# A change to a kernel

A Trainium2 kernel in raw Bass. Each change is traced through the code before it is run; then its result is given, and at the end why.

## The inputs

From the reference program:

~~~python
D_MODEL = 1024
BATCH = 1
SEQ = 256
DEPTH = 2
DEC_BATCH = 8
DEC_SEQ = 4
PAST_LEN = 1024
PAGE_SIZE = 128
HEAD_DIM = 64
ROT_DIM = HEAD_DIM // 4
ROPE_THETA = 500000.0
NORM_EPS = 1e-6
SCALE = HEAD_DIM ** -0.5
NEG_INF = -1e30
TINY = 1e-30
FORCE = 1e9
DIL_PATTERNS = ((128, 1), (512, 4), (2048, 16))
N_DIL = len(DIL_PATTERNS)
A_HEADS = 8
A_KV = 2
A_REP = A_HEADS // A_KV
A_WIDTH = A_HEADS * HEAD_DIM
A_QBLOCK = 128
B_WIDTH = D_MODEL // 2
CONV_W = 3
C_HEADS = 8
C_KV = 2
C_REP = C_HEADS // C_KV
C_WIDTH = C_HEADS * HEAD_DIM
CMP_LEN = 32
CMP_STRIDE = 16
CMP_HIDDEN = 2 * HEAD_DIM
SLC_BLOCK = 64
SLC_TOP = 16
WIN_C = 512
BAND = 128
C_QBLOCK = 64
N_NSA_ROWS = 4
N_BRANCH = 3
IN_NAMES = tuple(n for n, _ in IN_SPLITS)
IN_OFFSETS = tuple(int(v) for v in np.cumsum([w for _, w in IN_SPLITS])[:-1])
N_IN = sum(w for _, w in IN_SPLITS)
kernel_name = 'hybrid_dilated_conv_nsa_decoder_step'
~~~

The reference program's inputs, by name, type and shape:

~~~text
x_prompt: float32 [1, 256, 1024]
x_sample: float32 [8, 4, 1024]
cache_dil1_kv: float32 [2, 8, 128, 2, 2, 64]
cache_dil4_kv: float32 [2, 8, 512, 2, 2, 64]
cache_dil16_kv: float32 [2, 8, 1024, 2, 2, 64]
cache_win_kv: float32 [2, 8, 512, 2, 2, 64]
state_conv: float32 [2, 8, 2, 512]
cache_nsa_kv: float32 [2, 80, 128, 4, 2, 64]
page_table: int32 [8, 8]
norm_g: float32 [2, 1024]
w_in: float32 [2, 1024, 9752]
conv_w: float32 [2, 3, 512]
cmp_pe_k: float32 [2, 32, 64]
cmp_pe_v: float32 [2, 32, 64]
cmp_wk1: float32 [2, 2048, 128]
cmp_wk2: float32 [2, 128, 64]
cmp_wv1: float32 [2, 2048, 128]
cmp_wv2: float32 [2, 128, 64]
w_up_a: float32 [2, 512, 1024]
w_up_b: float32 [2, 512, 1024]
w_up_c: float32 [2, 512, 1024]
w_out: float32 [2, 1024, 1024]
final_norm_g: float32 [1024]
~~~

## The kernel

This version passes the check below. Parts that the changes do not touch are left out, as marked.

~~~python
import concourse.bass as bass
from concourse import mybir
import collections
import numpy as np
FP32 = mybir.dt.float32
BF16 = mybir.dt.bfloat16
I32 = mybir.dt.int32
R32 = mybir.dt.float32r
ALU = mybir.AluOpType
ACT = mybir.ActivationFunctionType
AX = mybir.AxisListType
P = 128
D_MODEL = 1024
KT = D_MODEL // P
DEPTH = 2
SEQ = 256
REQ = 8
NEW = 4
NS = REQ * NEW
T = SEQ + NS
# ... lines 21 to 27 left out
HD = 64
HALF_ROT = 8
THETA = 500000.0
KV = 2
REP = 4
HEADS = KV * REP
# ... lines 34 to 36 left out
WIDTH = 512
WT = WIDTH // P
# ... lines 39 to 48 left out
RB = REQ // HB
PARTS = (P, P, NS)
TOK0 = (0, P, 2 * P)
G_TOK = 7
KEYED = ("d1", "d4", "d16", "win", "slc")
NK = len(KEYED)
VW = NK * P
# ... lines 56 to 67 stand in the diff
S_WNEW = S_WIN + WIN
S_SNEW = S_WNEW + NS
# ... lines 70 to 75 left out
    at, out = 0, {}
# ... lines 77 to 81 left out
    layer = 0
def of_layer(key, layer):
    return (Now.layer if layer is None else layer, key)
class Signal:
    def __init__(self, nc, name, keys, by=1):
        self.sem, self.by, self.name = nc.alloc_semaphore(name), by, name
        self.place = {k: i + 1 for i, k in enumerate(keys)}
        assert len(self.place) == len(keys), name
        self.raised = 0
    def inc(self, key, layer=None):
        self.raised += 1
        assert self.place[of_layer(key, layer)] == self.raised, (self.name, key)
        return self.sem, self.by
    def at(self, key, layer=None):
        return self.sem, self.by * self.place[of_layer(key, layer)]
# ... lines 97 to 104 left out
        self.slot, self.nth, self.fills, self.last = {}, {}, {}, {}
# ... lines 106 to 114 left out
    def buf(self, key, layer=None):
        return self.slot[of_layer(key, layer)]
    def fill(self, key, layer=None):
        return self.full[self.buf(key, layer)], self.by
    def is_full(self, key, layer=None):
        return self.full[self.buf(key, layer)], self.by * self.fills[of_layer(key, layer)]
    def release(self, key):
        k = of_layer(key, None)
        assert k not in self.released, k
        self.released.add(k)
        return self.free[self.slot[k]], 1
    def is_free(self, key):
        return self.free[self.buf(key)], self.nth[of_layer(key, None)] - 1
    def is_used(self, key, layer=None):
        return self.free[self.buf(key, layer)], self.nth[of_layer(key, layer)]
    def before(self, key):
        return self.last[of_layer(key, None)]
def wait(eng, sem_value):
    if sem_value[1] > 0:
# ... lines 134 to 140 stand in the diff
    if br == "C":
        return [("slc", "win")]
# ... lines 143 to 151 left out
def steps(layer):
# ... lines 153 to 159 left out
    for i in range(len(TILES)):
        out.append(("proj", i))
        if i < 12:
# ... lines 163 to 197 stand in the diff
        step = [("feat",) + feats.pop(0)]
        return step + (splits(("feat", (n + 2) // 4), (n + 2) % 4) if n + 2 < len(FEATS) else []) + \
# ... lines 200 to 204 left out
    for i, u in enumerate(units):
# ... lines 206 to 219 left out
        if i >= 1:
            out.append(("pturn", units[i - 1], 0))
        if i % 2:
# ... lines 223 to 228 stand in the diff
    out += [("sscore", 0, "d4"), ("pv", units[-2])] + part(0, 0, 1, 0) + \
           [("sscore", 0, "mix"), ("cturn", 1), ("pturn", units[-1], 0)] + part(0, 0, 1, 1) + \
# ... lines 231 to 272 left out
def start(layer, i):
# ... lines 274 to 292 stand in the diff
    LAYERS = range(DEPTH)
# ... lines 294 to 296 left out
    of = lambda *kinds: [s for s in STEPS if s[0] in kinds]
    all_of = lambda *kinds: [(layer, s) for layer, s in ALL if s[0] in kinds]
    layered = lambda keys: [(layer, k) for layer in LAYERS for k in keys]
    place, row_end = {}, [0]
    def sb(name, shape, dt=FP32):
        place[name] = row_end[0]
        n = int(np.prod(shape[1:])) * (2 if dt == BF16 else 4)
        row_end[0] += -(-n // 32) * 32
        return nc.alloc_sbuf_tensor_at(name, shape, dt, offset=SBUF_BASE + place[name])
    def rounded(name, shape, tail="_r"):
# ... lines 307 to 309 left out
    ones = sb("ones", [P, P])
    ident = sb("ident", [P, P])
    identb = sb("identb", [P, P], BF16)
    masks = sb("masks", [P, NMASK], BF16)
    rot_c = sb("rot_c", [P, T])
    rot_s = sb("rot_s", [P, T])
# ... lines 316 to 327 left out
    xnT = sb("xnT", [P, KT, T])
    sb("xnT_high", [P, KT, T])
    xnT_high, xnT_low = rounded("xnT_high", [P, KT, T]), rounded("xnT", [P, KT, T])
# ... lines 331 to 333 left out
    kvp = sb("kvp", [P, 4608])
    v_prompt = kvp[:, 0:2 * VW].rearrange("p (t n) -> p t n", t=2)
    v_new = kvp[0:NS, 3072:3072 + VW]
    raw_cmp = kvp[:, 3072 + VW:3072 + VW + 2 * T].rearrange("p (k n) -> p k n", k=2)
# ... lines 338 to 344 left out
    g_hid, g_hidp, g_hidt = [old[:, 2820 + 64 * i:2820 + 64 * i + 2 * KV * NCP] for i in range(3)]
# ... lines 346 to 352 stand in the diff
    qTC = sb("qTC", [P, REP, SEQ])
# ... lines 354 to 362 left out
    short = sb("short", [P, 3072])
    prob = short[:, :].rearrange("p (s g n) -> p s g n", s=2, g=KV)
    srow = short[:, 0:S_ALL]
    PT = sb("PT", [P, 2, 768])
    swapped = PT[:, :, :].rearrange("p s n -> p (s n)")[:, 0:REP * T].rearrange("p (r n) -> p r n", r=REP)
    short_r, PT_r = rounded("short", [P, 3072]), rounded("PT", [P, WT, T])
    oT_high = [short_r[:, WT * T * i:WT * T * (i + 1)].rearrange("p (k n) -> p k n", k=WT) for i in range(2)] + \
        [PT_r[:, :, :]]
# ... lines 371 to 378 stand in the diff
    qTC_high = rounded("qTC", [P, 1024], "_high")
    m_low = [long_r[:, ft, :] for ft in range(KT)]
    m_high = [long_r[:, KT + ft, :] for ft in range(6)] + [qTC_r[:, i, :] for i in range(2)]
    big_r = [rounded(f"big{i}", [P, 4096]) for i in range(3)]
# ... lines 383 to 388 stand in the diff
    ustate = sb("ustate", [P, WT, 2 + REQ * 2])
# ... lines 390 to 392 left out
    prod = sb("prod", [P, T])
# ... lines 394 to 399 left out
    def col(at, n=1):
        return small[:, at:at + n]
    rn, eps = col(0, 3), col(3)
# ... lines 403 to 413 left out
    least, which, hitv, dropv = col(173), col(174), col(176, 16), col(192, 16)
    slcx = col(208, 3)
    sgt = sb("sgt", [P, HB, 3, HEADS])
    ps = [nc.alloc_psum_tensor(f"bank{i}", [P, 512], FP32) for i in range(8)]
    pj_keys = []
    tr_keys, sc_keys, o_keys, pt_keys = [], [], [], []
    for layer, s in ALL:
# ... lines 421 to 423 left out
        if k in ("gates", "ghid"):
# ... lines 425 to 431 stand in the diff
        if k == "score":
# ... lines 433 to 441 left out
    PJ = Ring(nc, "proj_bank", pj_keys, 2)
    TR = Ring(nc, "turn_bank", tr_keys, 2)
# ... lines 444 to 446 left out
    pj = lambda k: ps[PJ.buf(k)]
    tr = lambda k: ps[2 + TR.buf(k)]
# ... lines 449 to 480 left out
        sooner = [(z, j) for z in range(layer + 1) for j in (loads if z < layer else loads[0:loads.index(k)])]
# ... lines 482 to 516 left out
    sig = lambda name, keys, by=1: Signal(nc, name, layered(keys), by)
    layer_in = sig("layer_in", ["all"], 16 * 5)
# ... lines 519 to 527 stand in the diff
    xn_split = sig("xn_split", range(KT))
# ... lines 529 to 535 stand in the diff
    maxed = sig("max_ready", UNITS)
# ... lines 537 to 545 left out
    kc_done = sig("kc_roped", ["p", 0, 1])
# ... lines 547 to 551 left out
    b_ready = sig("mixer_b_ready", list(range(WT)))
# ... lines 553 to 562 stand in the diff
    tanhs = [s for s in STEPS if s[0] == "gate" or (s[0] == "feat" and s[1][0] == "z")]
# ... lines 564 to 568 left out
        before = tanhs[i - 4]
# ... lines 570 to 579 left out
        before = PTR.before(key)
        return pt_used(*before) if before else (None, 0)
    def big_used(layer, key):
        kind = key[0]
# ... lines 584 to 595 left out
        kind, which, hb = key
# ... lines 597 to 610 left out
    CONSTS = [(rot_c[:, :], a["rot_c"]), (rot_s[:, :], a["rot_s"]), (ident[:, :], a["ident"])]
    LATE = [(page_no[:, :], a["page_table"]), (identb[:, :], a["identb"]), (masks[:, :], a["masks"]),
            (blk_c[:, :], a["blk_c"]), (blk_s[:, :], a["blk_s"]), (overlap[:, :], a["overlap"]), (group_sum[:, :], a["group_sum"]),
            (same_q[:, :], a["same_q"]), (pick[:, :, :], a["pick"]), (row_head[:, :], a["row_head"]),
            (row_kv[:, :], a["row_kv"]), (row_some[:, :], a["row_some"]), (n_pads[:, :], a["n_pads"]), (number[:, :], a["number"])]
    def page_numbers(queue, z):
        queue.wait_ge(late_in, 16 * len(LATE))
        return [{i: queue.value_load(page_no[0:1, hb * RB * PAGES + i:hb * RB * PAGES + i + 1], min_val=0,
                                     max_val=NPH - 1) for i in page_share(("cmp", 1 - z, hb), z)}
                for hb in range(HB)]
    def load_pages(queue, key, z, numbers, requests=range(RB)):
        kind, which, hb = key
# ... lines 623 to 630 left out
        for i in page_share(key, z):
            b, g = divmod(i, PAGES)
            if b in requests:
                src = a["pool"][Now.layer, bass.ds(numbers[hb][i], 1), :, which + 2 * (kind == "slc"), :]
                queue.dma_start(pgb(key)[:, b, g, :], src.rearrange("a p n -> (a p) n")).then_inc(*PG[z].fill(key))
# ... lines 636 to 647 stand in the diff
                copies = [(n, b) for n in ("dil1", "dil4", "dil16", "win") for b in range(REQ)]
                def copy_cache(name, b):
                    old, new = a["cache_" + name], o["kept_" + name]
                    n = old.shape[2]
                    src = old[layer, b, NEW:n, :].rearrange("n c -> (n c)").rearrange("(s e) -> s e", s=16)
                    dst = new[layer, b, 0:n - NEW, :].rearrange("n c -> (n c)").rearrange("(s e) -> s e", s=16)
                    sp.dma_start(dst, src).then_inc(copied, 16)
                for key in loads:
# ... lines 656 to 673 left out
                    elif key == ("gate", 0, 2):
                        sp.wait_ge(*pages_used(layer, ("slc", 0, 1)))
                    for user in place_used_by(layer, key):
                        sp.wait_ge(*big_used(*user))
                    if key == ("tok", 0):
                        for dst, src in ((w_gc[:, :, :], a["w_gc"][layer]), (conv_w[:, :, :], a["conv_w"][layer]),
                                         (ustart[:, :, :, :], a["conv_state"][layer]), (w2[:, :, :], a["w2"][layer]),
# ... lines 681 to 688 stand in the diff
                        dst, src = buf[:, :], a["w_tok"][layer, key[1]]
                    elif kind == "feat":
                        dst, src = buf[:, :], a["w_feat"][layer, key[1]]
                    elif kind == "kA":
                        dst, src = buf[:, 0:RB * 896], a["k_a"][layer, key[1]]
# ... lines 694 to 713 left out
            for i in range(KT // 2):
                sp.wait_ge(y_ready, i + 1)
                sp.dma_start(o["y"][:, 2 * i:2 * i + 2, :], xnT[:, 2 * i:2 * i + 2, :]).then_inc(y_out, 16)
            sp.wait_ge(copied, 16 * DEPTH * len(copies))
# ... lines 718 to 726 stand in the diff
            n_stores, n_new = 0, 0
# ... lines 728 to 741 stand in the diff
# ... lines 742 to 766 left out
        def _(pe):
            mm = nc.tensor.matmul
            def precise(out, lhs, rhs, n, weights, quarter, ready=None):
                pe.wait_ge(*split_done.at(("split", weights, quarter)))
                for c in range(n):
                    if ready:
                        pe.wait_ge(*ready(c))
                    (lh, ll), (rh, rl) = lhs(c), rhs(c)
                    for i, (l, r) in enumerate(((lh, rh), (lh, rl), (ll, rh))):
                        last = mm(out, l, r, start=(c == 0 and i == 0), stop=(c == n - 1 and i == 2))
                return last
# ... lines 778 to 780 left out
            def transposes(key, parts):
                wait(pe, TR.is_free(key))
                for i, (out, in_) in enumerate(parts):
                    n = in_.shape[0]
                    last = nc.tensor.transpose(out, in_, ident[0:n, 0:n])
                last.then_inc(*TR.fill(key))
            for layer, s in ALL:
# ... lines 788 to 818 stand in the diff
                                      part[:, 2 * j + c, :].bitcast(FP32), start=(n == 0), stop=(n == 3),
                                      skip_group_check=True)
                    last.then_inc(*PJ.fill(s))
                elif k == "gct":
                    pe.wait_ge(*PJ.is_used(("gc",)))
                    if layer == 0:
                        pe.wait_ge(late_in, 16 * len(LATE))
                    wait(pe, TR.is_free(s))
                    for tt in range(3):
                        last = mm(tr(s)[0:PARTS[tt], 32 * tt:32 * tt + 24], gcT[:, TOK0[tt]:TOK0[tt] + PARTS[tt]],
                                  group_sum[:, :], start=True, stop=True, skip_group_check=True)
# ... lines 830 to 843 stand in the diff
                    item = ("feat", i // 4)
                    wait(pe, PJ.is_free(s))
                    q4 = i % 4
                    wh, wl = parts_of(item, q4)
                    precise(pj(s)[:, 0:T], lambda c: (wh[:, c, :], wl[:, c, :]),
                            lambda c: (xnT_high[:, c, :], xnT_low[:, c, :]), KT, item, q4).then_inc(*PJ.fill(s))
                elif k == "score":
                    _, u, j = s
# ... lines 852 to 858 stand in the diff
# ... lines 859 to 1125 left out
                elif k == "down":
                    _, nh, q4 = s
                    wait(pe, PJ.is_free(s))
                    wh, wl = parts_of(("down", nh), q4)
                    precise(pj(s)[:, 0:T], lambda c: (wh[:, c, :], wl[:, c, :]),
                            lambda c: (m_high[c], m_low[c]), KT, ("down", nh), q4,
                            lambda c: merged.at((c // 4, 2, c % 4))).then_inc(*PJ.fill(s))
# ... lines 1133 to 1192 stand in the diff
# ... lines 1193 to 1315 left out
                elif k == "cmpt":
                    act.wait_ge(*TR.is_full(s))
                    f(PTc[s[1]][:, :], tr(s)[0:64, 0:P], ACT.Copy).then_inc(*TR.release(s))
                elif k == "gate":
                    act.wait_ge(*PJ.is_full(s))
                    act.wait_ge(*tanh_free(s))
                    f(tanh[:, tanh_slot[s], :], pj(s)[:, 0:T], ACT.Tanh, scale=0.5).then_inc(*PJ.release(s))
# ... lines 1323 to 1333 stand in the diff
                ins.then_inc(dchain, 1)
                dve.wait_ge(dchain, n_link[0])
            def split(high, low, full):
# ... lines 1337 to 1346 stand in the diff
                return part, turned
# ... lines 1348 to 1352 left out
            for layer, s in ALL:
                Now.layer = layer
                k = s[0]
                if k == "start" and layer < DEPTH:
                    i = s[1]
                    dve.wait_ge(*x_rounded.at(s))
# ... lines 1359 to 1380 stand in the diff
                        .then_inc(*normed.inc(s))
                elif k == "nlow":
                    i = s[1]
                    dve.wait_ge(*norm_rounded.at(("norm", i)))
                    v.tensor_tensor(xnT_low[:, i, :], xnT[:, i, :], xnT_high[:, i, :].bitcast(FP32), ALU.subtract)\
# ... lines 1386 to 1392 stand in the diff
                    h_part, l_part, full = high_part(item, q), *(split_part(z, item, q) for z in (low(item), bigb(item)))
# ... lines 1394 to 1398 left out
                elif k == "osplit":
                    i = s[1]
                    dve.wait_ge(*o_rounded.at(i))
# ... lines 1402 to 1431 stand in the diff
                    dve.wait_ge(*layer_in.at("all"))
                    for kv in range(KV):
                        last = v.tensor_copy(cT[:, :, kv, P:P + 16], pe_c[:, :, :])
                        for par in range(2):
                            pairs = raw_cmp[HD * kv:HD * (kv + 1), :, 0:SEQ].rearrange("p k (n z) -> p k n z", z=2)
# ... lines 1437 to 1482 left out
                        v.scalar_tensor_tensor(oT[0 if kind == "za" else 2][:, kt, :], tn, 1.0, pj(s)[:, 0:T],
                                               ALU.add, ALU.mult).then_inc(*PJ.release(s))
# ... lines 1485 to 1587 left out
                        .then_inc(*hid_done.inc(s))
# ... lines 1589 to 1595 stand in the diff
                    cos, sin = (z[:, 0:min(n, 64)].unsqueeze(1).to_broadcast([P, max(n // 64, 1), min(n, 64)])
# ... lines 1597 to 1747 left out
        cos, sin = np.cos(ang).astype(f), np.sin(ang).astype(f)
# ... lines 1749 to 1796 left out
    at, total = mask_at()
# ... lines 1798 to 1810 left out
def layouts(x_prompt, x_sample, cache_dil1_kv, cache_dil4_kv, cache_dil16_kv, cache_win_kv, state_conv, cache_nsa_kv,
            page_table, norm_g, w_in, conv_w, cmp_pe_k, cmp_pe_v, cmp_wk1, cmp_wk2, cmp_wv1, cmp_wv2, w_up_a, w_up_b,
            w_up_c, w_out, final_norm_g):
    A = {}
    D = DEPTH
    x = np.concatenate([x_prompt.reshape(SEQ, D_MODEL), x_sample.reshape(NS, D_MODEL)])
    A["x"] = x.reshape(T, KT, P).transpose(2, 1, 0)
    at, cols = 0, {}
# ... lines 1819 to 1865 left out
    raw = cache_nsa_kv[:, :, :, 0:2].reshape(D, nph, 8, 8, 2, 2, KV, HD).transpose(0, 1, 4, 7, 5, 3, 6, 2)
    raw = raw.reshape(D, nph, P, 2, P)
# ... lines 1868 to 1899 left out
    raw = by_token(r["raw_rows"])
# ... lines 1901 to 1906 left out
        new = z[:, SEQ:].reshape(DEPTH, REQ, NEW, 2, KV, HD)
# ... lines 1908 to 1914 left out
~~~

## The check

Each version is built for the chip and then run in the instruction-level simulator with its race detector on. The run must end, and the outputs must be finite and agree with the reference within bounds. A version can fail by a data race, a semaphore race, a deadlock, NaN or inf, wrong values, a read of memory that it has not written, or a refusal by the build. The simulator fills memory that was never written with NaN and refuses most reads of bytes that still belong to an earlier tile.

## Change 1, to the kernel above

~~~diff
--- before.py
+++ after.py
@@ -56,12 +56,11 @@
 VCOL = {n: P * i for i, n in enumerate(KEYED)}
 A_TYPES = ("d1", "d4", "d16")
 FILLS_BANK = (("A", 0, REP - 1), ("A", 1, REP - 1), ("C", 1, REP - 1))
-TILES = [("k", t) for t in KEYED[0:4]] + [("v", t) for t in ("d1", "d4", "d16", "win")] + \
+TILES = [("v", t) for t in ("d1", "d4", "d16", "win")] + [("k", t) for t in KEYED[0:4]] + \
         [("k", "slc"), ("cmp", 0), ("cmp", 1), ("v", "slc")] + [("q", t, r) for t in range(4) for r in range(REP)]
-V_FIRST = TILES.index(("v", "d1"))
 V_SLC = TILES.index(("v", "slc"))
-RAW = 8
-ROPES = {TILES.index(("k", "win")): ("k", 0), TILES.index(("k", "slc")): ("k", 1)} | \
+K_FIRST, K_SLC = TILES.index(("k", "d1")), TILES.index(("k", "slc"))
+ROPES = {TILES.index(("k", "win")): ("k", 0), K_SLC: ("k", 1)} | \
         {TILES.index(("q", t, REP - 1)): ("q", t) for t in range(4)}
 MIX = P + K16 + 3 * NS
 S_MIX, S_WIN = D4, D4 + MIX
@@ -134,7 +133,7 @@
         eng.wait_ge(*sem_value)
 def prompt_units():
     return [(br, qt, r) for br in "AC" for qt in range(2) for r in range(REP)]
-FEATS = [("za", kt) for kt in range(WT)] + [("zc", kt) for kt in range(WT)] + \
+FEATS = [("zc", kt) for kt in range(WT)] + [("za", kt) for kt in range(WT)] + \
         [(kind, kt) for kt in range(WT) for kind in ("h", "c", "b", "zb")]
 def unit_types(u):
     br, qt, _ = u
@@ -163,35 +162,29 @@
             if i + 3 < 14:
                 out.append(of_tile("round", i + 3))
             out.append(of_tile("split", i + 2))
-        if i == 0:
-            out += [("root",), ("pout", 0)]
-        elif i == 1:
-            out += [("pout", 1), ("norm", 0), ("norm", 1)]
-        elif i == 2:
-            out += [("nlow", 0), ("nlow", 1), ("pout", 2), ("rnt",), ("norm", 2), ("norm", 3)]
-        elif i == 3:
-            out += [("nlow", 2), ("nlow", 3), ("pout", 3), ("norm", 4), ("norm", 5)]
-        elif i == 4:
-            out += [("nlow", 4), ("nlow", 5), ("norm", 6), ("norm", 7)]
-        elif i == 5:
-            out += [("nlow", 6), ("nlow", 7)]
-        elif i < 12:
+        root, first = (0, 1) if layer else (3, 4)
+        if i == root:
+            out.append(("root",))
+        elif i == first:
+            out += [("spread",), ("rots",), ("norm", 0), ("norm", 1)]
+        elif first < i < first + 3:
+            n = 2 * (i - first)
+            out += [("nlow", n - 2), ("nlow", n - 1), ("norm", n), ("norm", n + 1)]
+        elif i == first + 3:
+            out += [("nlow", 4), ("nlow", 5)]
+        elif 12 < i < 16:
+            out += [("nlow", z) for z in range(6, KT) if z == i - 8] + [("norm", z) for z in range(6, KT) if z == i - 7]
+        if i < 12:
             pass
         elif i < 14:
             out += tile_splits(2 * i - 10, 2 * i - 9)
         elif i + 4 < len(TILES) + 2:
             out += tile_splits(i + 4)
-        if i == RAW - 1:
-            out.append(("rope", "k", 0))
-        elif i in ROPES and i >= RAW:
+        if i in ROPES and ROPES[i] != ("q", 3):
             out.append(("rope",) + ROPES[i])
         if i == TILES.index(("cmp", 1)):
             out.append(("pairs",))
-        if RAW < i <= RAW + 3:
-            out.append(("vturn", i - RAW))
-        if i == V_SLC + 2:
-            out.append(("vturn", 0))
-    out += [("gc",), ("gct",)]
+    out += [("gc",)] + [("vturn", j) for j in range(4)] + [("gct",)]
     units, feats, late = prompt_units(), list(FEATS), []
     def next_feat():
         n = len(FEATS) - len(feats)
@@ -223,6 +216,8 @@
             out += next_feat()
         if len(unit_types(u)) == 2:
             out.append(("scale", u))
+        if i < 2:
+            out.append(("rope", "q", 3, i))
         out += blocks.get((i, 1), [])
     def part(hb, kind, p, bp):
         return [("hid", hb, kind, p, bp)]
@@ -274,19 +269,20 @@
     return [(layer, ("start", i)), (layer, ("square", i))]
 def program_steps():
     halves = lambda layer, q: [(layer, (kind, ("tok", 0), q)) for kind in ("round", "split")]
-    out = start(0, 0) + halves(0, 0) + [s for i in range(1, KT) for s in start(0, i)] + halves(0, 1)
+    starts = [start(0, i) for i in range(KT)]
+    out = sum(starts[0:4], []) + halves(0, 0) + sum(starts[4:], []) + halves(0, 1)
     out.append((0, ("round", ("tok", 0), 2)))
     for layer in range(DEPTH):
         out += steps(layer)
         for i in range(KT):
-            out += [(layer, ("down", i // 4, i % 4))] + start(layer + 1, i)
+            out += [(layer, ("down", i // 4, i % 4))] + start(layer + 1, i)[::-1 if layer + 1 == DEPTH else 1]
             if 2 <= i < 6:
                 out += [(layer, (kind, ("down", 1), i - 2)) for kind in ("round", "split")]
             elif i == 6 and layer + 1 < DEPTH:
                 out += halves(layer + 1, 0) + halves(layer + 1, 1)
             elif i == 7 and layer + 1 < DEPTH:
                 out.append((layer + 1, ("round", ("tok", 0), 2)))
-    return out + [(DEPTH, ("root",))] + [(DEPTH, ("y", i)) for i in range(KT // 2)]
+    return out + [(DEPTH, ("root",)), (DEPTH, ("spread",))] + [(DEPTH, ("y", i)) for i in range(KT // 2)]
 def trunk_program(nc, a, o):
     ALL = program_steps()
     STEPS = [s for layer, s in ALL if layer == 0]
@@ -346,7 +342,9 @@
     w_gc = sb("w_gc", [P, KT, 32])
     gct = sb("gct", [P, 3, 24])
     oT = [sb(f"oT_{m}", [P, WT, T]) for m in "abc"]
-    raw = oT[0:2]
+    raw_k = [oT[1][:, 0:4, :], oT[0][:, 0:1, :]]
+    raw_q = [oT[1], oT[0], oT[1], oT[0]]
+    raw_v = oT[2]
     qTA = long[:, 0:3 * REP * SEQ].rearrange("p (t r n) -> p t r n", t=3, r=REP)
     w1 = long[:, :].rearrange("p (k l n) -> p k l n", k=2, l=16)
     mT = long[:, 0:KT * T].rearrange("p (k n) -> p k n", k=KT)
@@ -371,8 +369,11 @@
     xg_high = short_r[:, 0:KT * T].rearrange("p (k n) -> p k n", k=KT)
     xg_low = rounded("kvp", [P, 4608])[:, 0:KT * T].rearrange("p (k n) -> p k n", k=KT)
     xg = short[:, 0:KT * T].rearrange("p (k n) -> p k n", k=KT)
-    rnB, total = short[:, KT * T:(KT + 1) * T], short[:, (KT + 1) * T:(KT + 2) * T]
-    squared_x = [PT[:, i, 0:T] for i in range(2)]
+    rnB, total = short[:, KT * T:(KT + 1) * T], short[:, (KT + 1) * T:(KT + 1) * T + 3 * P]
+    squared_x = [PT[:, i, 0:3 * P] for i in range(2)]
+    diag = PT[:, 0, 3 * P:6 * P]
+    rot_n = kvp[:, KT * T:(KT + 2) * T].rearrange("p (z n) -> p z n", z=2)
+    swapped_late = kvp[:, 1280:1280 + 2 * T].rearrange("p (r n) -> p r n", r=2)
     gcT = short[:, 2048 + KT * 32:2048 + KT * 32 + T]
     oT_low = [rounded(f"oT_{m}", [P, WT, T]) for m in "abc"]
     long_r, qTC_r = rounded("long", [P, 14, T]), rounded("qTC", [P, 2, T])
@@ -383,6 +384,7 @@
     paged_r = [rounded(f"paged{i}", [P, 4096]) for i in range(2)]
     kvp_r = rounded("kvp", [P, 2, 2048])
     o_sb = sb("o_sb", [P, P])
+    unused = sb("unused", [P, 8])
     n_ext = SEQ + 2 + REQ * 6
     hsb, uext = old[:, 1280:1280 + T], old[:, 1568:1568 + n_ext]
     ysb = old[:, 1874:1874 + n_ext]
@@ -425,7 +427,7 @@
             pj_keys.append((layer, s))
         if k == "hid" and s[4] == 0:
             pj_keys.append((layer, s[0:4]))
-        if k in ("root", "rnt", "vturn", "gct", "ghidt", "cturn", "cmpt", "sturn", "sgateA", "sgateC"):
+        if k in ("root", "spread", "vturn", "gct", "ghidt", "cturn", "cmpt", "sturn", "sgateA", "sgateC"):
             tr_keys.append((layer, s))
         if k == "pturn":
             tr_keys += [(layer, s[0:2] + (j,)) for j in turns_in(*s[1:])]
@@ -519,9 +521,8 @@
     w1_in = sig("w1_in", ["all"], 16)
     x_rounded = Signal(nc, "x_rounded", all_of("start"))
     x_split = Signal(nc, "x_split", [z for z in all_of("start") if z[0] < DEPTH])
-    squared = Signal(nc, "squared", all_of("square"))
-    summed = Signal(nc, "squares_summed", all_of("square"))
-    rooted = Signal(nc, "root_done", all_of("root"))
+    squared = Signal(nc, "squared", [z for z in all_of("square") if z[0] or z[1][1] == KT - 1])
+    summed = Signal(nc, "squares_summed", [z for z in all_of("square") if z[1][1] < KT - 1])
     inverted = Signal(nc, "norm_factor_ready", all_of("root"))
     normed = sig("normed", of("norm"))
     norm_rounded = sig("norm_rounded", of("norm"))
@@ -529,7 +530,8 @@
     high_done = Signal(nc, "weights_rounded", all_of("round"))
     split_done = Signal(nc, "weights_split", all_of("split"))
     o_split = sig("outputs_split", list(range(3)))
-    roped = sig("roped", [s[1:] for s in of("rope")])
+    ROPED = [s[1:] for s in of("rope")]
+    roped = sig("roped", ROPED)
     paired = sig("raw_rows_paired", ["all"])
     tanh_done = sig("tanh_done", [s for s in of("feat") if s[1][0] == "z"])
     u_state = sig("conv_state_ready", ["all"])
@@ -553,10 +555,10 @@
     o_rounded = sig("outputs_rounded", list(range(3)))
     merged = sig("merged", [s[1:] for s in of("up") if s[2]])
     pv_done = sig("values_weighted", [s for s in of("pv", "spv") if s[-1] not in FILLS_BANK + ("slc1",)])
-    dchain = nc.alloc_semaphore("dve_link")
+    dchain, pchain = nc.alloc_semaphore("dve_link"), nc.alloc_semaphore("pool_link")
     stored, stored_new = nc.alloc_semaphore("prompt_stored"), nc.alloc_semaphore("new_stored")
     copied = nc.alloc_semaphore("caches_copied")
-    x_in = [nc.alloc_semaphore(f"x{i}_in") for i in range(2)]
+    x_in = [nc.alloc_semaphore(f"x{i}_in") for i in range(KT // 2)]
     first_in = [nc.alloc_semaphore(f"first_weights{q}_in") for q in range(4)]
     g_in, const_in, late_in = [nc.alloc_semaphore(n) for n in ("norm_g_in", "constants_in", "late_constants_in")]
     set_up, y_ready, y_out = [nc.alloc_semaphore(n) for n in ("set_up", "y_ready", "y_out")]
@@ -636,12 +638,21 @@
     with nc.Block() as block:
         @block.sync
         def _(sp):
-            half = KT // 2
-            sp.dma_start(x[:, 0:half, :], a["x"][:, 0:half, :]).then_inc(x_in[0], 16)
             Now.layer = 0
-            for q in range(4):
+            def load_x(i):
+                sp.dma_start(x[:, 2 * i:2 * i + 2, :], a["x"][:, 2 * i:2 * i + 2, :]).then_inc(x_in[i], 16)
+            def load_first(q):
                 sp.dma_start(split_part(bigb(("tok", 0)), ("tok", 0), q), split_part(a["w_tok"][0, 0], ("tok", 0), q))\
                     .then_inc(first_in[q], 16)
+            load_x(0)
+            load_x(1)
+            load_first(0)
+            load_x(2)
+            load_x(3)
+            for q in range(1, 4):
+                load_first(q)
+            for dst, src in CONSTS:
+                sp.dma_start(dst, src).then_inc(const_in, 16)
             for layer in LAYERS:
                 Now.layer = layer
                 n_copies = 0
@@ -681,8 +692,6 @@
                                          (pe_c[:, :, :], a["cmp_pe"][layer])):
                             sp.dma_start(dst, src).then_inc(layer_in.sem, 16)
                         if layer == 0:
-                            for dst, src in CONSTS:
-                                sp.dma_start(dst, src).then_inc(const_in, 16)
                             continue
                     buf, kind = bigb(key), key[0]
                     if kind == "tok":
@@ -718,9 +727,11 @@
             sp.wait_ge(y_out, 16 * (KT // 2))
         @block.gpsimd
         def _(pool):
-            for dst, src in LATE:
-                pool.dma_start(dst, src).then_inc(late_in, 16)
-            numbers = page_numbers(pool, 0)
+            n_link = [0]
+            def link(ins):
+                n_link[0] += 1
+                ins.then_inc(pchain, 1)
+                pool.wait_ge(pchain, n_link[0])
             def store(dst, src, done=stored_new):
                 pool.dma_start(dst, src).then_inc(done, 16)
                 return 1
@@ -728,14 +739,32 @@
             for layer, s in ALL:
                 Now.layer = layer
                 k = s[0]
-                if s == ("rope", "k", 1):
+                if k == "square" and layer == 0:
+                    i = s[1]
+                    pool.wait_ge(x_in[i // 2], 16)
+                    own = total[:, 0:T] if i == 0 else squared_x[i % 2][:, 0:T]
+                    done = nc.gpsimd.tensor_tensor(own, x[:, i, :], x[:, i, :], ALU.mult)
+                    if i == 0:
+                        done.then_inc(*summed.inc(s))
+                    elif i < KT - 1:
+                        link(done)
+                        pool.wait_ge(*summed.at(("square", i - 1)))
+                        nc.gpsimd.tensor_tensor(total[:, 0:T], total[:, 0:T], own, ALU.add).then_inc(*summed.inc(s))
+                    else:
+                        done.then_inc(*squared.inc(s))
+                        for dst, src in LATE:
+                            pool.dma_start(dst, src).then_inc(late_in, 16)
+                        numbers = page_numbers(pool, 0)
+                elif s == ("rope", "k", 1):
                     pool.wait_ge(*roped.at(("k", 1)))
                     n_stores += store(o["keys_prompt"][layer], kT[:, :, :], stored)
                     n_new += store(o["keys_new"][layer], kTn[:, :, :])
-                elif s == ("vturn", 0):
+                elif k == "pairs":
                     pool.wait_ge(*PJ.is_used(("proj", TILES.index(("cmp", 1)))))
                     n_stores += store(o["raw_rows"][layer], raw_cmp, stored)
-                    pool.wait_ge(*TR.is_used(("vturn", 0)))
+                elif s == ("vturn", 3):
+                    for j in (2, 3):
+                        pool.wait_ge(*TR.is_used(("vturn", j)))
                     n_stores += store(o["values_prompt"][layer], v_prompt, stored)
                     n_new += store(o["values_new"][layer], v_new)
                 elif k == "scale" and s[1][0] == "C":
@@ -788,31 +817,35 @@
                 Now.layer = layer
                 k = s[0]
                 if k == "root":
-                    pe.wait_ge(*summed.at(("square", KT - 1)))
-                    pe.wait_ge(set_up, 4)
+                    pe.wait_ge(*summed.at(("square", KT - 2)))
+                    pe.wait_ge(set_up, 6)
                     wait(pe, TR.is_free(s))
-                    mm(tr(s)[:, 0:T], ones[:, :], total, start=True, stop=True).then_inc(*TR.fill(s))
-                elif k == "rnt":
+                    for n, part in enumerate((total, squared_x[(KT - 1) % 2])):
+                        if n:
+                            pe.wait_ge(*squared.at(("square", KT - 1)))
+                        for tt in range(3):
+                            last = mm(tr(s)[:, tt:tt + 1], part[:, P * tt:P * (tt + 1)], ones[:, 0:1],
+                                      start=(n == 0 and tt == 0), stop=(n == 1), skip_group_check=True)
+                    last.then_inc(*TR.fill(s))
+                elif k == "spread":
                     pe.wait_ge(*inverted.at(("root",)))
                     pe.wait_ge(const_in, 16 * len(CONSTS))
-                    transposes(s, [(tr(s)[0:PARTS[tt], tt:tt + 1], rnB[0:1, TOK0[tt]:TOK0[tt] + PARTS[tt]])
-                                   for tt in range(3)])
+                    wait(pe, TR.is_free(s))
+                    for tt, n in enumerate(PARTS):
+                        last = mm(tr(s)[:, P * tt:P * tt + n], ones[0:n, :], diag[0:n, P * tt:P * tt + n],
+                                  start=True, stop=True, skip_group_check=True)
+                    last.then_inc(*TR.fill(s))
                 elif k == "proj":
                     g, q4 = divmod(s[1], 4)
                     wait(pe, PJ.is_free(s))
                     wh, wl = parts_of(("tok", g), q4)
-                    if s[1] < RAW:
-                        done = precise(pj(s)[:, 0:T], lambda c: (wh[:, c, :], wl[:, c, :]),
-                                       lambda c: (xg_high[:, c, :], xg_low[:, c, :]), KT, ("tok", g), q4,
-                                       lambda c: x_split.at(("start", c)))
-                    else:
-                        done = precise(pj(s)[:, 0:T], lambda c: (wh[:, c, :], wl[:, c, :]),
-                                       lambda c: (xnT_high[:, c, :], xnT_low[:, c, :]), KT, ("tok", g), q4,
-                                       lambda c: xn_split.at(c))
-                    done.then_inc(*PJ.fill(s))
+                    precise(pj(s)[:, 0:T], lambda c: (wh[:, c, :], wl[:, c, :]),
+                            lambda c: (xg_high[:, c, :], xg_low[:, c, :]), KT, ("tok", g), q4,
+                            lambda c: x_split.at(("start", c))).then_inc(*PJ.fill(s))
                 elif k == "gc":
                     wait(pe, PJ.is_free(s))
                     pe.wait_ge(*layer_in.at("all"))
+                    pe.wait_ge(*xn_split.at(KT - 1))
                     for n, (c, part) in enumerate((c, part) for c in range(2) for part in (xnT_high, xnT_low)):
                         for j in range(4):
                             last = mm(pj(s)[32 * j:32 * (j + 1), 0:T], w_gc[:, 2 * j + c, :],
@@ -830,14 +863,14 @@
                     last.then_inc(*TR.fill(s))
                 elif k == "vturn":
                     j = s[1]
-                    for i in [V_SLC] if j == 0 else range(V_FIRST + 2, V_FIRST + 4):
+                    for i in [V_SLC] if j == 0 else range(2, 4):
                         pe.wait_ge(*PJ.is_used(("proj", i)))
                     if j == 0:
                         transposes(s, [(tr(s)[0:PARTS[tt], P * tt:P * (tt + 1)],
-                                        raw[0][:, 3, TOK0[tt]:TOK0[tt] + PARTS[tt]]) for tt in range(3)])
+                                        prod[:, TOK0[tt]:TOK0[tt] + PARTS[tt]]) for tt in range(3)])
                     else:
                         n = PARTS[j - 1]
-                        transposes(s, [(tr(s)[0:n, P * i:P * (i + 1)], raw[1][:, i, TOK0[j - 1]:TOK0[j - 1] + n])
+                        transposes(s, [(tr(s)[0:n, P * i:P * (i + 1)], raw_v[:, i, TOK0[j - 1]:TOK0[j - 1] + n])
                                        for i in range(4)])
                 elif k == "feat":
                     i = FEATS.index(s[1:])
@@ -852,7 +885,7 @@
                     br, qt, r = u
                     nk = P * (qt + 1)
                     if r == 0 and j == 0:
-                        pe.wait_ge(*roped.at(("q", 2 if br == "A" else 3)))
+                        pe.wait_ge(*roped.at(("q", 2) if br == "A" else ("q", 3, 1)))
                     for g in range(KV):
                         wait(pe, SC.is_free(s + (g,)))
                     for i, t in enumerate(unit_types(u)[j]):
@@ -1133,60 +1166,59 @@
         @block.scalar
         def _(act):
             f = nc.scalar.activation
-            half = KT // 2
             act.dma_start(gT[:, :, :], a["norm_g"]).then_inc(g_in, 16)
-            act.dma_start(x[:, half:KT, :], a["x"][:, half:KT, :]).then_inc(x_in[1], 16)
+            act.wait_ge(set_up, 6)
             for layer, s in ALL:
                 Now.layer = layer
                 k = s[0]
                 if k == "start":
                     i = s[1]
+                    if i == 0:
+                        f(unused[:, layer:layer + 1], eps, ACT.Sqrt)
                     if layer == 0:
                         if i == 0:
                             act.wait_ge(g_in, 16)
-                        act.wait_ge(x_in[2 * i // KT], 16)
+                        act.wait_ge(x_in[i // 2], 16)
                     else:
                         act.wait_ge(*PJ.is_used(("down", i // 4, i % 4), layer - 1))
                     f(xg_high[:, i, :] if layer < DEPTH else xg[:, i, :], x[:, i, :], ACT.Identity,
                       scale=gT[:, layer, i:i + 1]).then_inc(*x_rounded.inc(s))
-                elif k == "square":
+                elif k == "square" and layer:
                     i = s[1]
+                    if layer == DEPTH:
+                        act.wait_ge(*PJ.is_used(("down", i // 4, i % 4), layer - 1))
                     if i >= 2:
                         act.wait_ge(*summed.at(("square", max(i - 2, 1))))
-                    f(squared_x[i % 2], x[:, i, :], ACT.Square).then_inc(*squared.inc(s))
+                    f(squared_x[i % 2][:, 0:T], x[:, i, :], ACT.Square).then_inc(*squared.inc(s))
                 elif k == "root":
-                    act.wait_ge(set_up, 4)
                     act.wait_ge(*TR.is_full(s))
-                    f(rnB, tr(s)[:, 0:T], ACT.Sqrt, bias=eps).then_inc(*TR.release(s))
-                elif k == "rnt":
+                    f(rn, tr(s)[:, 0:3], ACT.Sqrt, bias=eps, scale=1.0 / D_MODEL).then_inc(*TR.release(s))
+                elif k == "spread" and layer < DEPTH:
                     act.wait_ge(*TR.is_full(s))
-                    f(rn[:, 0:2], tr(s)[:, 0:2], ACT.Copy)
-                    f(rn[0:NS, 2:3], tr(s)[0:NS, 2:3], ACT.Copy).then_inc(*TR.release(s))
+                    f(rnB, tr(s)[:, 0:T], ACT.Copy).then_inc(*TR.release(s))
                 elif k == "norm":
                     act.wait_ge(*normed.at(s))
                     f(xnT_high[:, s[1], :], xnT[:, s[1], :], ACT.Copy).then_inc(*norm_rounded.inc(s))
-                elif k == "proj" and s[1] >= V_FIRST:
+                elif k == "proj" and TILES[s[1]][0] != "cmp":
                     i = s[1]
                     g, q4 = divmod(i, 4)
                     act.wait_ge(*PJ.is_full(s))
                     kind = TILES[i][0]
-                    if kind == "q" and q4 == 0 and g >= 5:
-                        act.wait_ge(*roped.at(("q", g - 5)))
-                    elif kind == "q" and q4 == 0 and g == 4:
-                        act.wait_ge(*roped.at(("k", 1)))
-                    elif i == RAW:
-                        act.wait_ge(*roped.at(("k", 0)))
-                    dst = raw_cmp[:, TILES[i][1], :] if kind == "cmp" else raw[g % 2][:, q4, :]
+                    if kind == "q" and q4 == 0:
+                        act.wait_ge(*roped.at((("k", 0), ("k", 1), ("q", 0), ("q", 1))[g - 3]))
+                    dst = raw_q[g - 3][:, q4, :] if kind == "q" else prod[:, :] if i == V_SLC else \
+                        raw_v[:, q4, :] if kind == "v" else raw_k[i // K_SLC][:, q4, :]
                     f(dst, pj(s)[:, 0:T], ACT.Copy, scale=SCALE if kind == "q" else 1.0).then_inc(*PJ.release(s))
                 elif k == "vturn":
                     act.wait_ge(*TR.is_full(s))
                     j = s[1]
                     if j == 0:
                         slc = slice(VCOL["slc"], VCOL["slc"] + P)
-                        f(v_prompt[:, :, slc], tr(s)[:, 0:2 * P].rearrange("p (t n) -> p t n", t=2), ACT.Copy)
-                        f(v_new[:, slc], tr(s)[0:NS, 2 * P:3 * P], ACT.Copy).then_inc(*TR.release(s))
+                        for tt, n in enumerate(PARTS):
+                            last = f(v_prompt[:, tt, slc] if tt < 2 else v_new[:, slc], tr(s)[0:n, P * tt:P * (tt + 1)],
+                                     ACT.Identity, scale=rn[0:n, tt:tt + 1])
+                        last.then_inc(*TR.release(s))
                     else:
-                        act.wait_ge(*TR.is_used(("rnt",)))
                         f(v_prompt[:, j - 1, 0:512] if j < 3 else v_new[:, 0:512], tr(s)[0:PARTS[j - 1], :], ACT.Identity,
                           scale=rn[0:PARTS[j - 1], j - 1:j]).then_inc(*TR.release(s))
                 elif k == "round":
@@ -1323,11 +1355,13 @@
         @block.vector
         def _(dve):
             v = nc.vector
-            v.memset(ones[:, :], 1.0 / D_MODEL).then_inc(set_up, 1)
             v.memset(eps, EPS).then_inc(set_up, 1)
+            v.memset(ones[:, :], 1.0).then_inc(set_up, 1)
+            v.memset(total[:, T:3 * P], 1.0).then_inc(set_up, 1)
+            v.memset(squared_x[1][:, T:3 * P], 0.0).then_inc(set_up, 1)
             v.memset(qblk[:, :, :, :], 0.0).then_inc(set_up, 1)
             v.memset(kcz[:, :, :], 0.0).then_inc(set_up, 1)
-            dve.wait_ge(set_up, 4)
+            dve.wait_ge(set_up, 6)
             n_link = [0]
             def link(ins):
                 n_link[0] += 1
@@ -1337,10 +1371,9 @@
                 link(v.tensor_copy(high, full))
                 return v.tensor_tensor(low, full, high.bitcast(FP32), ALU.subtract)
             SWAP = [i ^ HALF_ROT if i < 2 * HALF_ROT else i for i in range(32)]
-            def turn_pairs(part):
+            def turn_pairs(part, turned):
                 n = part.shape[1]
-                turned = swapped[:, 0:n, :]
-                cos, sin = (z[:, :].unsqueeze(1).to_broadcast([P, n, T]) for z in (rot_c, rot_s))
+                cos, sin = (rot_n[:, z, :].unsqueeze(1).to_broadcast([P, n, T]) for z in range(2))
                 link(v.stream_shuffle(turned, part, SWAP))
                 v.tensor_tensor(turned, turned, sin, ALU.mult)
                 link(v.tensor_tensor(part, part, cos, ALU.mult))
@@ -1359,22 +1392,36 @@
                     v.scalar_tensor_tensor(xg_low[:, i, :], x[:, i, :], gT[:, layer, i:i + 1],
                                            xg_high[:, i, :].bitcast(FP32), ALU.mult, ALU.subtract)\
                         .then_inc(*x_split.inc(s))
-                elif k == "square":
+                elif k == "square" and layer:
                     i = s[1]
+                    if i == 0:
+                        v.memset(total[:, T:3 * P], 1.0)
+                        v.memset(squared_x[1][:, T:3 * P], 0.0)
+                    if i == KT - 1:
+                        continue
                     dve.wait_ge(*squared.at(s))
                     if i == 0:
-                        v.tensor_copy(total, squared_x[0]).then_inc(*summed.inc(s))
+                        v.tensor_copy(total[:, 0:T], squared_x[0][:, 0:T]).then_inc(*summed.inc(s))
                     else:
                         dve.wait_ge(*summed.at(("square", i - 1)))
-                        v.tensor_tensor(total, total, squared_x[i % 2], ALU.add).then_inc(*summed.inc(s))
+                        v.tensor_tensor(total[:, 0:T], total[:, 0:T], squared_x[i % 2][:, 0:T], ALU.add)\
+                            .then_inc(*summed.inc(s))
                 elif k == "root":
                     dve.wait_ge(*TR.is_used(s))
-                    v.reciprocal(rnB, rnB).then_inc(*inverted.inc(s))
-                    dve.wait_ge(*inverted.at(s))
-                elif k == "pout":
-                    dve.wait_ge(*PJ.is_full(("proj", s[1])))
-                    v.tensor_tensor(raw[0][:, s[1], :], pj(("proj", s[1]))[:, 0:T], rnB, ALU.mult)\
-                        .then_inc(*PJ.release(("proj", s[1])))
+                    link(v.reciprocal(rn, rn))
+                    if layer == 0:
+                        dve.wait_ge(const_in, 16 * len(CONSTS))
+                    for tt, n in enumerate(PARTS):
+                        last = v.tensor_scalar(diag[0:n, P * tt:P * tt + n], ident[0:n, 0:n], rn[0:n, tt:tt + 1], None,
+                                               ALU.mult)
+                    last.then_inc(*inverted.inc(s))
+                elif k == "rots":
+                    dve.wait_ge(*TR.is_used(("spread",)))
+                    v.tensor_tensor(rot_n[:, 0, :], rot_c[:, :], rnB, ALU.mult)
+                    link(v.tensor_tensor(rot_n[:, 1, :], rot_s[:, :], rnB, ALU.mult))
+                elif k == "proj" and TILES[s[1]][0] == "cmp":
+                    dve.wait_ge(*PJ.is_full(s))
+                    v.tensor_tensor(raw_cmp[:, TILES[s[1]][1], :], pj(s)[:, 0:T], rnB, ALU.mult).then_inc(*PJ.release(s))
                 elif k == "norm":
                     i = s[1]
                     v.scalar_tensor_tensor(xnT[:, i, :], x[:, i, :], gT[:, layer, i:i + 1], rnB, ALU.mult, ALU.mult)\
@@ -1386,7 +1433,9 @@
                         .then_inc(*xn_split.inc(i))
                 elif k == "y":
                     two = slice(2 * s[1], 2 * s[1] + 2)
-                    v.tensor_tensor(xnT[:, two, :], xg[:, two, :], rnB.unsqueeze(1).to_broadcast([P, 2, T]), ALU.mult)\
+                    dve.wait_ge(*TR.is_full(("spread",)))
+                    v.tensor_tensor(xnT[:, two, :], xg[:, two, :],
+                                    tr(("spread",))[:, 0:T].unsqueeze(1).to_broadcast([P, 2, T]), ALU.mult)\
                         .then_inc(y_ready, 1)
                 elif k == "split":
                     item, q = s[1:]
@@ -1402,30 +1451,36 @@
                     v.tensor_tensor(oT_low[i][:, :, :], oT[i][:, :, :], oT_high[i].bitcast(FP32), ALU.subtract)\
                         .then_inc(*o_split.inc(i))
                 elif k == "rope":
-                    kind, t = s[1:]
+                    kind, t = s[1:3]
                     i = next(j for j in ROPES if ROPES[j] == (kind, t))
                     g = i // 4
                     for j in range(max(4 * g, i - 1), i + 1):
                         dve.wait_ge(*PJ.is_used(("proj", j)))
-                    if layer == 0:
-                        dve.wait_ge(const_in, 16 * len(CONSTS))
-                    if (kind, t) != ("k", 0):
-                        dve.wait_ge(*roped.at(("k", t - 1) if kind == "k" else ("q", t - 1) if t else ("k", 1)))
-                    part, turned = turn_pairs(raw[g % 2][:, 0:i - 4 * g + 1, :])
+                    sooner = ROPED[ROPED.index(s[1:]) - 1]
+                    if s[1:] != ROPED[0]:
+                        dve.wait_ge(*roped.at(sooner))
+                    if (kind, t) == ("q", 3):
+                        reps = slice(2 * s[3], 2 * s[3] + 2)
+                        part, turned = turn_pairs(raw_q[t][:, reps, :], swapped_late)
+                    elif kind == "q":
+                        reps = slice(0, REP)
+                        part, turned = turn_pairs(raw_q[t][:, reps, :], swapped[:, reps, :])
+                    else:
+                        part, turned = turn_pairs(raw_k[t], swapped[:, 0:raw_k[t].shape[1], :])
                     if kind == "k":
                         types = slice(4 * t, min(4 * t + 4, NK))
                         v.tensor_tensor(kT[:, types, :], part[:, :, 0:SEQ], turned[:, :, 0:SEQ], ALU.add)
                         last = v.tensor_tensor(kTn[:, types, :], part[:, :, SEQ:T], turned[:, :, SEQ:T], ALU.add)
                     else:
-                        dst = qTA[:, t, :, :] if t < 3 else qTC[:, :, :]
+                        dst = qTA[:, t, :, :] if t < 3 else qTC[:, reps, :]
                         v.tensor_tensor(dst, part[:, :, 0:SEQ], turned[:, :, 0:SEQ], ALU.add)
                         for kv in range(KV):
                             rows = slice(HD * kv, HD * (kv + 1))
                             new, new_turned = (z[rows, :, SEQ:T].rearrange("p r (b t) -> p b r t", b=REQ)
                                                for z in (part, turned))
                             out = qblk[rows, t, :, :].rearrange("p h (b k r t) -> p (h b) k r t", b=RB, k=KV, r=REP)
-                            last = v.tensor_tensor(out[:, :, kv, :, :], new, new_turned, ALU.add)
-                    last.then_inc(*roped.inc((kind, t)))
+                            last = v.tensor_tensor(out[:, :, kv, reps, :], new, new_turned, ALU.add)
+                    last.then_inc(*roped.inc(s[1:]))
                 elif k == "pairs":
                     for kind in range(2):
                         dve.wait_ge(*PJ.is_used(("proj", TILES.index(("cmp", kind)))))
@@ -1589,7 +1644,7 @@
                 elif k in ("gkc", "kc"):
                     who = "p" if k == "gkc" else s[1]
                     dve.wait_ge(*PJ.is_used(s))
-                    dve.wait_ge(*(roped.at(("q", 3)) if who == "p" else kc_done.at("p" if who == 0 else 0)))
+                    dve.wait_ge(*(roped.at(("q", 3, 1)) if who == "p" else kc_done.at("p" if who == 0 else 0)))
                     n = NCP if k == "gkc" else 256
                     part, turned = kcr[:, 0:n], kct[:, 0:n]
                     by_block = lambda z: z.rearrange("p (b n) -> p b n", n=min(n, 64))
~~~

### Trace

1. Hunks in order.
- `TILES`: v first, then k; `RAW` and `V_FIRST` go, `K_SLC` comes. `FEATS`: zc before za.
- `steps`: `root` and `spread` at i=3,4 (layer 0) or 0,1 (layer 1). `rots` is new, `pout` and `rnt` go, norms 6 and 7 are late, all `vturn` follow `gc`, and `rope q 3` is split over units 0 and 1.
- `program_steps`: start order; square before start in layer 2; a final `spread`.
- Buffers: `raw_k`, `raw_q`, `raw_v` over `oT`; `total` and `squared_x` widened to 384; `diag`, `rot_n`, `swapped_late`; `unused` adds 32 bytes.
- Semaphores: `squared` and `summed` re-keyed, `rooted` gone, `pchain`, four `x_in`, `set_up` to 6.
- SP loads reordered. Pool does layer 0 squares, then the LATE loads. PE: root by columns, spread, all proj from `xg`. ACT and DVE follow.

2. Extents. T=288. `total` is short 2592..2976, within 3072. `rnB` is 2304..2592. In PT, `squared_x[0]` is 0..384, `diag` 384..768, `squared_x[1]` 768..1152. In kvp, `xg_low` is 0..2304, `rot_n` 2304..2880, `swapped_late` 1280..1856, `v_prompt` 0..1280, `v_new` 3072..3712, `raw_cmp` 3712..4288. Live overlaps to test are `v_prompt` and `swapped_late` against `xg_low`, and `gcT` (2304..2592) against `rnB`.

3. Pool squares, layer 0. i=0 writes `total`, summed=1. i=1 writes `squared_x[1]`, links, waits summed 1, adds, summed=2. i=3 rewrites `squared_x[1]`; is add 1 finished? At i=2, `pool.wait_ge(*summed.at(("square", i - 1)))` waited for 2, so yes. i=7 rewrites slot 1, last read by add 5; i=6 waited for it. Squared becomes 1. The two shared-count questions (one semaphore raised by Pool, then by ACT or DVE) close by the waits: the layer 1 increments come after `down`, which PE reaches only behind its root waits on both. The trace order gpsimd, scalar, vector also satisfies the `place` assertion: squared 1, then 2..17; summed 1..7, then 8.. .

4. Root matmul. PE waits summed(6) and set_up 6; the six setup memsets are eps, ones, two tails, qblk, kcz. Does the single start break columns 1 and 2? The start at n=0, tt=0 clears the bank bits; the Trainium skill's PSUM page says later matmuls without the flag overwrite where the bit is clear and add where it is set. So n=0 overwrites columns 1 and 2, and n=1 adds. The tail rows give 128·1+0, finite under Sqrt. `scale=1.0 / D_MODEL` replaces the old ones value.

5. Later layers. DVE memsets both tails at square 0, after its `down` 0 work, so PE is past `up`, the last reader of `oT_high[2]` in PT. The tails are disjoint from ACT's 0:T writes. PE's wait on summed(6) comes from a later DVE op. ACT's square 7 waits summed(5), which frees slot 1. DVE skips 7 and PE waits squared(7) directly.

6. Inverse and spread. DVE waits for ACT's release, links the reciprocal of `rn`, waits const_in in layer 0 for `ident`, writes `diag` [n,n] for n=128,128,32, and the last op raises `inverted`. PE multiplies `ones[0:n, :]` by it: [128,n], each column holding its token's factor. Only written diag columns are read. ACT copies to `rnB`; `rots` waits for that release. Does `rots` read rot_c unloaded? The const_in wait in root precedes it on DVE.

7. Final layer. ACT runs square 7, start 7, root. `y` has no direct wait on `xg`; DVE's root waited for ACT's root release, which follows start 7 on the strict FIFO. `y` waits `TR.is_full(("spread",))` and takes one PSUM input, as the VectorE rules permit. No release follows, and no later TR key needs the slot.

8. Projections. PE reads xg to tile 27, each c waiting x_split. Slots alternate; tiles 9 and 10 are released by DVE, others by ACT, but each refill waits for the release, so counts stay serial. Tile 9 reads `rnB`, after `rots`. K and q get the factor through rot_n, v through rn, cmp through rnB: each once.

9. raw reuse. k0 uses oT[1], k1 uses oT[0][0:1]. q0 into oT[1] waits roped k0; q1 into oT[0] waits k1; q2 waits q0; q3 waits q1: `(("k", 0), ("k", 1), ("q", 0), ("q", 1))[g - 3]`. Values stay in oT[2] until the vturns; zc feats overwrite it only after their PJ is full, behind vturn on PE. v slc sits in `prod`.

10. oT[0] holds q3 until rope (q,3,1) after unit 1, and za feats write oT[0]. Zc now takes the first four feats, so za starts with the fifth. The per-unit feat calls are mostly left out; 24 feats over 16 units suggests about three by unit 1. A prompt output needing za before it is ready is likewise in unseen lines; `FILLS_BANK` shows the A banks filling only at r=3. Neither shows a fault.

11. Norms. Layer 0: norm 0,1 at i=4; 2,3 at 5; 4,5 at 6; nlow 4,5 at 7. Then i=13 norm 6; i=14 nlow 6, norm 7; i=15 nlow 7. Layer 1 has the same order from i=1. `gc` waits `xn_split.at(KT - 1)`, which covers all feats. A gcT write that follows a full gc bank therefore follows every rnB read, the norms and cmp included.

12. vturn. The removed rnt wait on ACT: PE's vturn follows spread, which waited `inverted`, so a full TR bank implies the reciprocal is done. The v_prompt writes follow tile 27 on PE, so xg_low is free. Does PE's pv see all values now that vturn 0 is first? gct takes the slot of vturn 2, and the next TR user takes that of vturn 3; both wait for release. Pool waits on vturn 2 and 3, different slots, before the store.

13. rope q 3. Halves [0:2] and [2:4]; waits on tiles 26 and 27 prove xg_low is finished. The second waits roped (q,3,0) before reusing `swapped_late`. rot_n is untouched by v_prompt. Score C and gkc wait (q,3,1). The split keeps the rope off PT, which pturn fills from unit 1. Shapes [P,2,T] match, and so do the qblk slices.

14. Deadlock. Each new wait names an earlier step, or its own step where another engine raises the count. LATE loads follow Pool's square 7, which needs only x_in[3], issued early by SP. ACT's raised set_up wait depends only on DVE memsets. `numbers` is assigned before any page load step.

15. Layer 1 overwrite of raw_cmp moves from ACT to DVE. The wait for the layer 0 store is in unseen lines; DVE already had to respect the value store before writing xg_low in the same kvp, counted on the same `stored`. No fault is shown.

16. Forecast: no fault is found in the printed lines. The riskiest new access is `swapped_late` over xg_low, closed by the waits on tiles 26 and 27 with PE completing in order. Residual doubt lies in hidden layouts keyed by TILES and FEATS, feat timing, and the unseen store wait. A pass is expected.

Verdict before the run: it passes the check (chance of passing: 77 in 100).

### Result

The version passed the check. It also gave the right result on a Trainium2 chip.

## Why change 1 passed

A near version failed with a data race:

~~~text
RaceCondition: Single-core race (core 0)
READ(kvp_79) without proper synchronization with prior op WRITE(kvp_79) which is Activation instruction #81, but this READ is only synchronized with Activation instructions through #80. The current op is SDMA packets on SWDGE queue 0 (qPoolDynamic) engines 0,1,2,3,4,5,6,7,8,9,10,11,12,13,14,15 (#17 on engine 0).
Prior Instruction I-12024 : ACT Activation wait:S[turn_bank1_full]>=2 out=[dt.float32@kvp_79_set:[[4608, 128], [1, 512]]] in=[dt.float32@bank3_set:[[512, 128], [1, 512]], 0, dt.float32@small_120_set:[[256, 128], [1, 1]], 0] func=ActivationFunctionType.Identity  update:S[turn_bank1_free]++1
[cut]
~~~

From that version to this one:

~~~diff
--- before.py
+++ after.py
@@ -760,8 +760,10 @@
                     n_stores += store(o["keys_prompt"][layer], kT[:, :, :], stored)
                     n_new += store(o["keys_new"][layer], kTn[:, :, :])
-                elif s == ("vturn", 0):
+                elif k == "pairs":
                     pool.wait_ge(*PJ.is_used(("proj", TILES.index(("cmp", 1)))))
                     n_stores += store(o["raw_rows"][layer], raw_cmp, stored)
-                    pool.wait_ge(*TR.is_used(("vturn", 0)))
+                elif s == ("vturn", 3):
+                    for j in (2, 3):
+                        pool.wait_ge(*TR.is_used(("vturn", j)))
                     n_stores += store(o["values_prompt"][layer], v_prompt, stored)
                     n_new += store(o["values_new"][layer], v_new)
~~~

The change moves `("vturn", 0)` from last of the four turns to first, after `gc`, while Pool still stores `v_prompt` and `v_new` from kvp. Counting layer 0's TR keys over two slots: root and spread take nth 1 of slots 0 and 1, vturn 0 and 1 take nth 2, vturn 2 and 3 take nth 3.

The near version stored at `s == ("vturn", 0)` after only `pool.wait_ge(*TR.is_used(("vturn", 0)))`. The message names the ACT write that waits `turn_bank1_full` >= 2, with 128 partitions and 512 columns. That is vturn 1's write of `v_prompt[:, j - 1, 0:512]`; the DMA was ordered only through Activation #80, likely vturn 0's last copy.

In the kernel before the change the same wait was enough, because vturn 0 came last and ACT is strict FIFO. Now `for j in (2, 3):` waits for the third release of both slots, so all four turns have landed before the DMA starts. `raw_cmp` is stored at `pairs`, after the DVE release of tile 10, which follows tile 9 in DVE order.

The deciding rule, from the message and the code: a DMA's wait must cover the last write of every byte it reads.

The trace in hindsight. The forecast was right. Step 12 decided it: "Pool waits on vturn 2 and 3, different slots, before the store." It gives that wait one line and does not say that the old wait on vturn 0 would have left turns 1 to 3 unordered. Step 10 rested on left-out feat lines and a guess of about three feats by unit 1; step 15 rested on the unseen wait for the layer 0 store before `raw_cmp` is rewritten. The pass settles both for this check, and the chip run gave the right result. Step 16 named `swapped_late` as the riskiest access; the near run shows that the value store was the tighter place.

To carry over. When a change reorders the writers of a buffer that a DMA stores, check that the store's wait covers the write that is now last on each engine that writes it, and not only the one that used to be last.
